# A change to a kernel

A Trainium2 kernel in raw Bass. Each change is traced through the code before it is run; then its result is given, and at the end why.

## The inputs

From the reference program:

~~~python
D_MODEL = 1024
BATCH = 1
SEQ = 256
DEPTH = 1
D_MIX = D_MODEL
SC_WIDTH = D_MIX // 4
SC_GROUPS = 4
SC_KERNEL = 3
GDN_WIDTH = D_MIX // 2
GDN_HEADS = 4
GDN_HEAD_DIM = GDN_WIDTH // GDN_HEADS
GDN_CONV = 4
GDN_CHUNK = 64
SB_WIDTH = D_MIX - SC_WIDTH - GDN_WIDTH
SB_HEADS = 4
SB_HEAD_DIM = SB_WIDTH // SB_HEADS
SB_BLOCK = 128
D_FF = 256 * ((8 * D_MODEL // 3 + 255) // 256)
FFN_CONV = 3
NORM_EPS = 1e-6
SPLIT_SIZES = (SC_WIDTH, SC_WIDTH, SC_WIDTH,
               GDN_WIDTH, GDN_WIDTH, GDN_WIDTH, GDN_WIDTH, GDN_HEADS, GDN_HEADS,
               SB_WIDTH, SB_WIDTH, SB_WIDTH)
D_IN_PROJ = 3 * SC_WIDTH + 4 * GDN_WIDTH + 2 * GDN_HEADS + 3 * SB_WIDTH
HEAD_DIM = 64
N_DIFF_HEADS = D_MODEL // 256
DIFF_WIDTH = N_DIFF_HEADS * 2 * HEAD_DIM
N_NAT_HEADS = D_MODEL // 128
NAT_WIDTH = N_NAT_HEADS * HEAD_DIM
MIX_WIDTH = DIFF_WIDTH + NAT_WIDTH
GRID_W = 64
NAT_KH_MAX = 8
NAT_KW = 16
Q_BLOCK = 128
N_EXPERTS = 32
TOP_K = 4
D_FF_EXPERT = D_MODEL
MOE_BLOCK = 128
def setup_inputs(seed=0):
    out = dict(first_inputs(seed))
    for name, value in second_inputs(seed + 1).items():
        if name != "x":
            out[name + "_2"] = value
    return out
def setup_inputs(seed=0):
    import zlib
    import numpy as np
    out = dict(_drawn_inputs(seed))
    spreads = {}
    factors = {'g_post_mix_2': 2.681,
     'lam_k2_2': 8.0,
     'g_subln_2': 2.942,
     'nat_rpb_2': 5.052,
     'g_post_ffn_2': 8.0,
     'b1_2': 8.0,
     'b2_2': 8.0}
    for name, (base, spread) in spreads.items():
        noise = np.random.default_rng([zlib.crc32(name.encode()), seed]).standard_normal(out[name].shape)
        drawn = base * np.exp(spread * noise) if base else spread * noise
        out[name] = __import__('jax').numpy.asarray(drawn.astype(out[name].dtype))
    for name, factor in factors.items():
        out[name] = (out[name] * factor).astype(out[name].dtype)
    return out
~~~

## The kernel

This version passes the check below. Parts that the changes do not touch are left out, as marked.

~~~python
from contextlib import ExitStack
import numpy as np
import concourse.bass as bass
from concourse import mybir
F32 = mybir.dt.float32
I32 = mybir.dt.int32
BF16 = mybir.dt.bfloat16
F32R = mybir.dt.float32r
ALU = mybir.AluOpType
ACT = mybir.ActivationFunctionType
AX_X = mybir.AxisListType.X
P = 128
D = 1024
L = 256
KC = D // P
T = L // P
DFF = 2816
# ... lines 18 to 21 left out
NE = 32
# ... lines 23 to 26 left out
NPIECE = 4096
PIN, PADA, PMO, PUP, PDN, PIN2, POUT = 7, 12, 2, 11, 6, 6, 2
FIRST = dict(inp=0)
# ... lines 30 to 36 left out
NSLOT1, NLOW, NSLOT = 4, 8, 9
# ... lines 38 to 51 left out
NVEC = _at
def first_block_and_moe(nc, consts, vecs, stream, bada, rows, natb, w1, w2, b1, b2, x, out):
    ctx = ExitStack()
    with ctx:
# ... lines 56 to 60 left out
        flat = ctx.enter_context(nc.psum_tensor("acc", [P, 8 * 512], F32))
        sems = {}
        def S(name):
            if name not in sems:
                sems[name] = ctx.enter_context(nc.semaphore(name))
            return sems[name]
# ... lines 67 to 84 left out
        def at(off, n):
            assert off >= LOW or off + n <= LOW
            return low[:, off:off + n] if off < LOW else high_part[:, off - LOW:off - LOW + n]
# ... lines 88 to 91 left out
        ring = three(at(0, NLOW * NPIECE), NLOW)
        WORK = NSLOT1 * NPIECE
# ... lines 94 to 96 left out
        HT = three(at(base + 4096, 2048), KC)
        YT = three(at(base + 6144, 2048), KC)
        CST, VEC = base + 8192, base + 8192 + NCONST
        BC = VEC + NVEC
        EX = BC + 3072
        assert TOTAL - EX >= 5632 + 150
        WFIN, G1B, G2B = (at(BC + 1024 * i, 1024) for i in range(3))
        def const(name):
            o, w = CO[name]
            return at(CST + o, w)
        def vec(name):
            o, w = VO[name]
            return at(VEC + o, w)
        ident, ones, before, after = const("ident"), const("ones"), const("before"), const("after")
        upto, same = const("upto"), const("same")
        level = three(const("level"), 6)
        def W(i, n=1024):
            return at(WORK + 1024 * i, n)
# ... lines 115 to 127 left out
        MODC = small(32)
        GW1, GW2 = small(8), small(8)
# ... lines 130 to 132 left out
        KT, QT, VT, GZ, ABC, BBC, EG, DT, MLT, ATM, XI, XIT, KB, KD, VB, WT = (W(i) for i in range(16))
# ... lines 134 to 138 left out
        SB1 = at(base + 4096, 768)
        SB2 = at(base + 4096 + 768, 768)
        MODR = at(base + 2048, 1536)
        SCREP = at(base + 4096 + 1536, 256)
# ... lines 143 to 149 stand in the diff
        DO = W(13)
        DSQ = W(14)
        DRS = W(15)
        def r32(name, off, n):
            return nc.alloc_sbuf_tensor_at(name, [P, n], F32R, offset=mem_at + 4 * off)[:, :]
        HI = [r32(f"w_hi{i}", WORK + 8192 + NPIECE * i, NPIECE) for i in range(2)]
        LO = [r32(f"w_lo{s}", NPIECE * s, NPIECE) for s in range(NSLOT1)]
        XHI, XLO = three(r32("x_hi", base + 6144, 2048), KC), three(r32("x_lo", base + 4096, 2048), KC)
        GTHI, GTLO = r32("gt_hi", WORK, 22 * L), r32("gt_lo", EX, 22 * L)
        WAB = [r32("ab_hi", EX, 64), r32("ab_lo", EX + 64, 64)]
        SPLIT = [n for part, count in (("inp", PIN), ("up", PUP), ("dn", PDN), ("in2", PIN2))
                 for n in range(FIRST[part], FIRST[part] + count)]
# ... lines 162 to 170 stand in the diff
            return at(tmp[0] - n, n)
        LG, MASK, EE, GATE, PM = (three(temp(64), T) for _ in range(5))
# ... lines 173 to 177 left out
        B2 = at(tmp[0], 1024)
        GLU, LIN, SIG, HID, AT = (temp(256) for _ in range(5))
# ... lines 180 to 185 left out
        slot_base = [len([n for n in range(NSTREAM) if n % NSLOT1 == s]) if s < NSLOT1 else 0 for s in range(NSLOT)]
        ESTEP = 3
        EPIECES = 6 * ESTEP
        NTURN = NE // ESTEP
        assert EPIECES % NSLOT == 0
# ... lines 191 to 196 stand in the diff
            eng.wait_ge(S(f"slot{n % NSLOT1}_loaded"), 16 * taken(n))
            return ring[:, n % NSLOT1, :]
        def used(n):
            for part, one, ends in (("out", "out_k", "out_done"), ("in2", "proj2", None), ("dn", "down_k", "down_done"),
                                    ("up", "up", None), ("mo", "mo_k", "mo_done"), ("ada", "ada", None), ("inp", "proj", None)):
                if n >= FIRST[part]:
                    j = n - FIRST[part]
                    if part in ("inp", "in2"):
                        return S(one), 2 * j + 2
                    if part == "ada":
                        return S(one), j // 4 + 1
                    if part == "up":
                        return S(one), j + 1
                    last = {"mo": PMO, "dn": PDN, "out": POUT}[part] - 1
                    return (S(ends), 4) if j == last else (S(one), j + 1)
        @block.sync
        def _(sp):
            sp.dma_start(at(base, 2048), x).then_inc(S("x_in"), 16)
            sp.dma_start(at(CST, NCONST), consts).then_inc(S("const_in"), 16)
            sp.dma_start(at(VEC, NVEC), vecs).then_inc(S("vec_in"), 16)
            def load(n):
                if n >= NSLOT1:
                    sp.wait_ge(*used(n - NSLOT1))
                sp.dma_start(ring[:, n % NSLOT1, :], stream[n]).then_inc(S(f"slot{n % NSLOT1}_loaded"), 16)
            for n in range(FIRST["ada"]):
                load(n)
            sp.dma_start(at(BC, 3072), rows).then_inc(S("rows_in"), 16)
            sp.wait_ge(S("xT"), 4)
# ... lines 225 to 236 stand in the diff
                sp.dma_start(slot_of(n), src.rearrange("a p n -> (a p) n"))\
                  .then_inc(S(f"slot{n % NSLOT}_loaded"), 16)
            early = [s for s in range(NSLOT1) if (s - NSTREAM) % NSLOT1 < NSLOT1 - POUT]
            for n in early + list(range(NSLOT1, NLOW)) + [s for s in range(NSLOT1) if s not in early]:
                if n < NSLOT1:
                    sp.wait_ge(*used(NSTREAM - NSLOT1 + (n - NSTREAM) % NSLOT1))
                elif n == NSLOT1:
                    sp.wait_ge(*step("y_diff"))
# ... lines 245 to 251 stand in the diff
            with sp.Fori(0, NTURN) as i:
                for j in range(EPIECES):
                    sp.wait_ge(S("wused"), EPIECES * i + j + 1)
                    expert_piece(i, NSLOT + j)
            for n in range(NSLOT + NTURN * EPIECES, NE * 6):
                sp.wait_ge(S("wused"), n - NSLOT + 1)
                expert_piece(0, n)
            for t in range(T):
                sp.wait_ge(S("x5"), t + 1)
                sp.dma_start(out[:, 1024 * t:1024 * t + 1024], X[:, t, :]).then_inc(S("stored"), 16)
            sp.wait_ge(S("stored"), 32)
        def pe_norm(i):
            pe = nc.tensor
            pe.wait_ge(S("xn"), T * i)
            if i == 1:
                pe.wait_ge(S("const_in"), 16)
            for k in range(KC):
                for t in range(T):
                    o = 512 * (k // 2) + 256 * (k % 2) + 128 * t
                    last = nc.tensor.transpose(flat[:, o:o + 128], XN[:, t, 128 * k:128 * k + 128], ident)
# ... lines 272 to 279 stand in the diff
                for t in range(T):
                    for h in range(2):
                        last = nc.tensor.matmul(bank(first_bank + 2 * t + h), lhs[:, k, 128 * t:128 * t + 128],
                                                wp[:, 1024 * (k % 4) + 512 * h:1024 * (k % 4) + 512 * h + 512],
                                                start=(k == 0), stop=(k == nk - 1))
                        if k == nk - 1:
# ... lines 286 to 292 stand in the diff
            def one(o, cols, t, w, x, **flags):
# ... lines 294 to 304 stand in the diff
            nc.tensor.wait_ge(S("lo_ready"), i + 1)
            lasts = []
            for o, cols, t in regions:
                for k in range(KC):
                    last = one(o, cols, t, wl, xh, start=False, stop=(k == KC - 1), skip_group_check=True)
                lasts.append(last)
            return lasts
        def conv_free(eng, g):
            if g < 6:
                eng.wait_ge(S("gconv_done"), g + 1)
            elif g < 9:
                eng.wait_ge(S("proj_act"), g - 5)
            elif g == 9:
                eng.wait_ge(*step("sc_prod"))
            else:
                eng.wait_ge(S("proj_act"), g - 6)
        @block.tensor
        def _(pe):
            mm = nc.tensor.matmul
            pe_norm(1)
            for j in range(PIN):
                regions = []
# ... lines 327 to 535 left out
            pe.wait_ge(S("gtb_in"), 2)
            pe.wait_ge(*step("y_sc"))
# ... lines 538 to 547 stand in the diff
                    pe.wait_ge(S("fconv_done"), 2 * (j - 1))
                up(j, i0 + j, LO[(FIRST["up"] + j) % NSLOT1], HI[(i0 + j) % 2], norm=2 if j == 0 else None)
# ... lines 550 to 564 stand in the diff
                            for h in range(2):
                                o = 1024 * (k % 4) + 512 * h
                                last = mm(bank(2 * t + h), g[:, k, 128 * t:128 * t + 128], wh[:, o:o + 512],
                                          start=(k == 0 and g is gh), stop=False)
                last.then_inc(S("hi_used"), 1)
                pe.wait_ge(S("lo_ready"), i + 1)
                for t in range(T):
                    for h in range(2):
                        for k in ks:
                            o = 1024 * (k % 4) + 512 * h
                            last = mm(bank(2 * t + h), gh[:, k, 128 * t:128 * t + 128], wl[:, o:o + 512],
                                      start=False, stop=(k == 2 * PUP - 1))
                        if j == PDN - 1:
                            last.then_inc(S("down_done"), 1)
# ... lines 579 to 581 left out
            for j in range(PIN2):
                n = FIRST["in2"] + j
                i = SPLIT.index(n)
                regions = []
# ... lines 586 to 595 left out
                lasts[len(lasts) // 2 - 1].then_inc(S("proj2"), 1)
                lasts[-1].then_inc(S("proj2"), 1)
# ... lines 598 to 678 left out
            for i, a in enumerate((PM, GATE)):
# ... lines 680 to 690 left out
                o = 2048 + 128 + NPMAX * t
                last = mm(flat[:, o:o + NPMAX], GTT[0:32, 128 * t:128 * t + 128], OH[0:32], start=True, stop=True)
# ... lines 693 to 699 stand in the diff
                       start=True, stop=False, skip_group_check=True)
            def gather():
# ... lines 702 to 749 left out
            def one_pass(p, loaded, release):
# ... lines 751 to 767 left out
                last.then_inc(S("at"), 1)
# ... lines 769 to 779 left out
            def expert(i, j):
                def loaded(r):
                    n = 6 * j + r
                    s = n % NSLOT
                    pe.wait_ge(S(f"slot{s}_loaded"), 16 * (EPIECES // NSLOT) * i + 16 * (slot_base[s] + n // NSLOT + 1))
                    return slot_of(n)
                first = pe.value_load(passes[0:1, bass.ds(ESTEP * i + j, 1)], min_val=0, max_val=NPMAX - 1)
                more = pe.value_load(passes[0:1, bass.ds(ESTEP * i + j + NE, 1)], min_val=0, max_val=L // CAP - 1)
# ... lines 788 to 794 left out
            for j in range(NE - NTURN * ESTEP):
                expert(NTURN, j)
            n_passes = pe.value_load(passes[0:1, 64:65], min_val=NE, max_val=NPMAX - 1)
            pe.wait_ge(S("y_in"), n_passes + 1)
            pe.wait_ge(S("sgt_in"), n_passes + 1)
# ... lines 800 to 831 stand in the diff
                n[0] += 1
                ins.then_inc(S(name), 1)
                eng.wait_ge(S(name), n[0])
            return link
        def act_square(i):
            a = nc.scalar
            if i == 1:
                a.wait_ge(S("x_in"), 16)
            else:
# ... lines 841 to 879 stand in the diff
            v.reciprocal(mean, mean).then_inc(S("rinv"), 1)
# ... lines 881 to 906 stand in the diff
                    for c in range(2):
                        ch = 2 * pp + c
# ... lines 909 to 914 stand in the diff
            for j in range(3):
# ... lines 916 to 921 stand in the diff
            f(SCB, bank(2), ACT.Copy).then_inc(S("proj_act"), 1)
            a.wait_ge(S("proj"), 12)
            f(SBQ, bank(3), ACT.Copy, scale=0.125).then_inc(S("proj_act"), 1)
            a.wait_ge(S("proj"), 13)
            f(SBK, bank(0), ACT.Copy).then_inc(S("proj_act"), 1)
            a.wait_ge(S("proj"), 14)
            f(SBV, bank(1), ACT.Copy).then_inc(S("proj_act"), 1)
            link(f(silc, vec("c"), ACT.Silu))
            a.wait_ge(S("gu"), 3)
            link(f(v8, v8, ACT.Exp, scale=-1.0))
            f(v8, v8, ACT.Ln, bias=1.0).then_inc(S("gl"), 1)
            f(ea4, vec("alog"), ACT.Exp).then_inc(S("gl"), 1)
            f(e8, e8, ACT.Exp, scale=-1.0).then_inc(S("gl"), 1)
# ... lines 935 to 940 left out
            f(OT, OT, ACT.Sqrt, scale=1.0 / P).then_inc(S("l2s"), 1)
# ... lines 942 to 950 left out
            for m in range(M8):
                last = f(KD[:, 128 * m:128 * m + 128], flat[:, 3072 + 128 * m:3072 + 128 * m + 128], ACT.Copy,
                         scale=EGL[:, m:m + 1])
            last.then_inc(S("krow_in"), 1)
            for l in range(6):
# ... lines 956 to 958 left out
                f(YL[:, 0:512], bank(0), ACT.Copy).then_inc(S("yl_act"), 1)
            a.wait_ge(*step("w"))
            f(WT, bank(2, 2), ACT.Copy).then_inc(*signal("wt_in"))
            for n in range(1, NCH):
                a.wait_ge(S("qs"), n)
                o3 = OS.rearrange("p (h c) -> p h c", h=NH)[:, :, 64 * n:64 * n + 64]
                f(o3, flat[:, 2560:2816].rearrange("p (h c) -> p h c", h=NH), ACT.Copy).then_inc(S("os"), 1)
# ... lines 966 to 969 left out
            for hp in range(2):
# ... lines 971 to 975 left out
                link(f(SB1, SB1, ACT.Exp, scale=-1.0))
                f(SB1, SB1, ACT.Ln, bias=1.0).then_inc(S("sb_ln"), 1)
                a.wait_ge(S("sb_lb"), hp + 1)
                f(SB2, SB2, ACT.Exp).then_inc(S("sb_exp"), 1)
                a.wait_ge(S("sb_o"), hp + 1)
# ... lines 981 to 987 stand in the diff
                o = 2048 + 1024 * (j % 2)
                uc = (UC, UC2)[j % 2]
                if j >= 2:
                    a.wait_ge(S("gt"), j - 1)
                for c in range(4):
# ... lines 993 to 1007 stand in the diff
            a.wait_ge(*step("lams"))
            f(lam2[:, 2:4], flat[:, 0:2], ACT.Exp).then_inc(*signal("elam"))
            def probs(u):
                s = three(SC[u % 2], T)
                a.wait_ge(S("nmax"), u + 1)
                for t in range(T):
                    last = f(s[:, t, :], s[:, t, :], ACT.Exp, bias=nmx[:, 2 * (u % 2) + t:2 * (u % 2) + t + 1],
                             accum_out=sme[:, 2 * (u % 2) + t:2 * (u % 2) + t + 1])
                    last.then_inc(S("probs"), 1)
            def evac(v):
# ... lines 1018 to 1020 left out
                f(PT[v % 2], bank(2 + v % 2), ACT.Copy).then_inc(S("pt"), 1)
# ... lines 1022 to 1032 left out
            f(DO, bank(4, 2), ACT.Copy).then_inc(*signal("do"))
            f(YT[:, 4:8, :], three(bank(6, 2), 4), ACT.Copy).then_inc(*signal("y_nat"))
# ... lines 1035 to 1041 left out
            a.wait_ge(S("rinv"), NORMS.index("m") + 1)
# ... lines 1043 to 1047 left out
            f(H2R[:, 1, :], bank(2, 2), ACT.Copy).then_inc(S("h2r_in"), 1)
            a.wait_ge(S("h"), 1)
            f(XG.rearrange("p a b -> p (a b)"), flat[:, 3584:3840], ACT.Copy).then_inc(S("xg"), 1)
            a.wait_ge(*step("cum_in"))
            n_passes = a.value_load(passes[0:1, 64:65], min_val=NE, max_val=NPMAX - 1)
            with a.Fori(0, n_passes) as p:
                a.wait_ge(S("glu"), p + 1)
                f(SIG, GLU, ACT.Sigmoid, scale=1.702).then_inc(S("sig"), 1)
                a.wait_ge(S("sgtp"), p + 1)
                a.wait_ge(S("scat"), p + 1)
                f(SGT, flat[:, 3584:3840], ACT.Copy).then_inc(S("sgt_in"), 1)
                a.wait_ge(S("at"), p + 1)
                f(AT, flat[:, 2560:2816], ACT.Copy).then_inc(S("at_in"), 1)
                a.wait_ge(S("h"), p + 2)
                f(XG.rearrange("p a b -> p (a b)"), flat[:, 3584:3840], ACT.Copy).then_inc(S("xg"), 1)
                a.wait_ge(S("w2"), p + 1)
                f(YS, flat[:, 3072:3328], ACT.Copy).then_inc(S("y_in"), 1)
# ... lines 1065 to 1069 left out
            a.wait_ge(S("rinv"), NORMS.index("e") + 1)
            f(rstd, mean, ACT.Sqrt).then_inc(S("rstd"), 1)
        @block.vector
        def _(v):
# ... lines 1074 to 1088 stand in the diff
                    for tap in (2, 1, 0):
                        sh = 3 - tap
                        for c in range(2):
                            ch = 2 * pp + c
                            o = 512 * (g % 4) + 256 * c
                            d = dst[:, L * ch + sh:L * ch + L]
                            last = stt(d, flat[:, o:o + 256 - sh], gconv[:, 4 * j + ch, tap:tap + 1], d, ALU.mult, ALU.add)
                            if tap:
# ... lines 1097 to 1104 stand in the diff
            ab = flat[:, 2048:2064].rearrange("p (t c) -> p t c", t=T)
            v.wait_ge(*step("ab_done"))
            link(tt(three(u8, T), ab[:, :, 0:4], vec("dtb").unsqueeze(1).broadcast_to([P, T, 4]), ALU.add))
            link(v.tensor_copy(three(e8, T), ab[:, :, 4:8]))
# ... lines 1109 to 1112 left out
            stt(three(A8, T), three(u8, T), -1.0, ea4.unsqueeze(1).broadcast_to([P, T, 4]), ALU.mult, ALU.mult).then_inc(*signal("a8"))
# ... lines 1114 to 1116 left out
            v.tensor_copy(three(ABC, M8), A8.unsqueeze(2).broadcast_to([P, M8, P])).then_inc(S("abc"), 1)
            v.tensor_copy(three(BBC, M8), BET.unsqueeze(2).broadcast_to([P, M8, P])).then_inc(S("abc"), 1)
            v.wait_ge(S("act_chain"), 1)
            v.wait_ge(S("proj"), 14)
            v.tensor_copy(three(SCREP, KC), silc.unsqueeze(2).broadcast_to([P, KC, 32])).then_inc(*signal("screp"))
# ... lines 1122 to 1126 left out
            for i in range(2):
# ... lines 1128 to 1131 left out
                if i == 0:
# ... lines 1133 to 1136 left out
                    tt(EGL, GLAST, GCOL, ALU.subtract).then_inc(*signal("egl_d"))
# ... lines 1138 to 1158 left out
            tt(three(ATM, M8), three(ATM, M8), upto.unsqueeze(1).broadcast_to([P, M8, P]), ALU.mult).then_inc(*signal("atm"))
# ... lines 1160 to 1175 left out
            def cross(l):
                tt(three(CL, M8), three(MLT, M8), level[:, l, :].unsqueeze(1).broadcast_to([P, M8, P]), ALU.mult).then_inc(S("cl"), 1)
# ... lines 1178 to 1195 left out
            for tap in (2, 1, 0):
                sh = 2 - tap
# ... lines 1198 to 1247 left out
            for hp in range(2):
# ... lines 1249 to 1258 left out
                if hp == 0:
                    v.wait_ge(*step("modc"))
                    link(v.tensor_copy(MODC, flat[:, 3584:3616]))
                    link(stt(GW1, MODC[:, 8:16], 1.0, vec("pre_mix"), ALU.add, ALU.mult))
                    link(stt(GW2, MODC[:, 24:32], 1.0, vec("pre_ffn"), ALU.add, ALU.mult))
# ... lines 1264 to 1267 left out
            def residual(done, signal, n):
                for t in range(T):
                    for h in range(2):
                        v.wait_ge(S(done), 2 * t + h + 1)
                        last = tt(X[:, t, 512 * h:512 * h + 512], X[:, t, 512 * h:512 * h + 512], bank(2 * t + h), ALU.add)
# ... lines 1273 to 1285 stand in the diff
                    sh = 2 - tap
                    for c in range(4):
                        last = stt(uc[:, 256 * c + sh:256 * c + 256], flat[:, o + 256 * c:o + 256 * c + 256 - sh],
# ... lines 1289 to 1300 stand in the diff
            v.reciprocal(mean, mean).then_inc(S("rinv"), 1)
            v.wait_ge(S("rstd"), NORMS.index("f") + 1)
            for t in range(T):
# ... lines 1304 to 1313 stand in the diff
            link(tt(nlam, lam2[:, 3:4], lam2[:, 2:3], ALU.subtract))
            ts(nlam, nlam, -0.2, None, ALU.add).then_inc(*signal("nlam"))
            v.wait_ge(*step("nlam"))
            def softmax(u):
# ... lines 1318 to 1325 left out
                if u < 8:
                    slope = 2.0 ** (-8.0 * (u // 2 + 1) / NH)
                    stt(s, const("dist"), -slope, z, ALU.mult, ALU.add).then_inc(S("sc_in"), 1)
                else:
                    v.wait_ge(S("window"), 1)
                    tt(s, NB[:, 512 * (u - 8):512 * (u - 8) + 512], z, ALU.add).then_inc(S("sc_in"), 1)
# ... lines 1332 to 1364 left out
            link(ts(DO, DO, vec("subln"), 1.0 - 0.2, ALU.mult, ALU.mult))
            v.wait_ge(*step("drstd"))
            tt(YT[:, 0:4, :], three(DO, NH), three(DRS, NH), ALU.mult).then_inc(*signal("y_diff"))
            def gated(which, ready, gate, signal):
                v.wait_ge(S("ssq"), SQUARES[which])
                s4 = ssq.rearrange("p (t h) -> p t h", t=T)
                link(tt(mean.unsqueeze(2), s4[:, :, 0:1], s4[:, :, 1:2], ALU.add))
                link(ts(mean, mean, 1.0 / D, EPS, ALU.mult, ALU.add))
                v.reciprocal(mean, mean).then_inc(S("rinv"), 1)
                v.wait_ge(S("rstd"), NORMS.index(which) + 1)
                for t in range(T):
                    for h in range(2):
                        hs = slice(512 * h, 512 * h + 512)
                        link(stt(XN[:, t, hs], bank(2 * t + h), rstd[:, t:t + 1], gate[:, hs], ALU.mult, ALU.mult))
# ... lines 1379 to 1386 stand in the diff
            link(tt(LG, three(flat[:, 2048:2112], T), vec("brt").unsqueeze(1).broadcast_to([P, T, NE]), ALU.add))
            link(v.tensor_copy(LX[:, :, 0:32], LG))
# ... lines 1389 to 1394 left out
            tt(EE, LG, V8[:, :, 0:1].broadcast_to([P, T, NE]), ALU.subtract).then_inc(*signal("lgs"))
# ... lines 1396 to 1400 left out
            tt(GATE, EE, GSUM.unsqueeze(2).broadcast_to([P, T, NE]), ALU.mult).then_inc(S("gate"), 1)
# ... lines 1402 to 1434 left out
            slot = const("slot")
# ... lines 1436 to 1439 left out
            def select_gated(p):
                v.tensor_copy(OHB[0:3 * NE, :], OH[0:3 * NE, bass.ds(p, 1)].broadcast_to([3 * NE, CAP])).then_inc(S("ohb"), 1)
# ... lines 1442 to 1497 left out
def _layout(inputs):
# ... lines 1499 to 1501 left out
    vec = np.zeros((P, NVEC), np.float32)
# ... lines 1503 to 1532 left out
    up = g["w_ffn_up"][0].reshape(D, 2, PUP, 256).transpose(0, 2, 1, 3).reshape(D, 2 * DFF)
# ... lines 1534 to 1544 left out
    nb = g["nat_rpb_2"][0][:, dr[:, None, :, None], dc[None, :, None, :]].reshape(8, T, P, L)
    w1 = g["w1_2"][0].reshape(NE, 4, 2, P, 4, 256, 2).transpose(0, 1, 3, 2, 4, 6, 5).reshape(NE * 4, P, NPIECE)
    w2 = g["w2_2"][0].reshape(NE, 2, 4, P, 1024).transpose(0, 1, 3, 2, 4).reshape(NE * 2, P, NPIECE)
    b1 = g["b1_2"][0].reshape(NE, 4, 256, 2).transpose(0, 1, 3, 2).reshape(NE, 2048)
# ... lines 1549 to 1566 left out
~~~

## The check

Each version is built for the chip and then run in the instruction-level simulator with its race detector on. The run must end, and the outputs must be finite and agree with the reference within bounds. A version can fail by a data race, a semaphore race, a deadlock, NaN or inf, wrong values, a read of memory that it has not written, or a refusal by the build. The simulator fills memory that was never written with NaN and refuses most reads of bytes that still belong to an earlier tile.

## Change 1, to the kernel above

~~~diff
--- before.py
+++ after.py
@@ -143,7 +143,7 @@
         UC = W(6)
         UC2 = W(7)
         DQ, DK, NQ, NK, DV, NV = (W(i) for i in range(6))
-        NB = W(6, 4096)
+        NB = at(EX, 4096)
         SC = [W(10, 512), at(WORK + 10240 + 512, 512)]
         PA = [W(11, 512), at(WORK + 11 * 1024 + 512, 512)]
         PT = [W(12, 512), at(WORK + 12 * 1024 + 512, 512)]
@@ -162,9 +162,10 @@
         def slot_of(n):
             s = n % NSLOT
             return ring[:, s, :] if s < NLOW else at(base + 4096, NPIECE)
-        B1P = at(EX, 1024).bitcast(BF16)
-        B1 = at(EX + 2048, 2048)
-        tmp = [EX + 1024, EX + 5632]
+        B1P = at(EX + 4608, 1024).bitcast(BF16)
+        B1 = W(6, 2048)
+        B1PARTS = 5
+        tmp = [EX, EX + 4608]
         def temp(n):
             tmp[0] += n
             assert tmp[0] <= tmp[1]
@@ -191,6 +192,14 @@
         block = ctx.enter_context(nc.Block())
         def taken(n, slots=NSLOT1):
             return n // slots + 1
+        I_UP = SPLIT.index(FIRST["up"])
+        def wait_hi(eng, i, past_up=None):
+            past_up = i > I_UP if past_up is None else past_up
+            if not past_up and i in (0, I_UP):
+                eng.wait_ge(S("hi_dve"), (0, I_UP).index(i) + 1)
+            else:
+                eng.wait_ge(S("hi_act"), i - 1 if past_up else i)
+        IN_ORDER, X_ORDER = (0, 1, 2, 3), (0, 2, 1, 3)
         UPEEL = 3
         assert (FIRST["up"] + UPEEL) % NSLOT1 == 0 and (PUP - UPEEL) % NSLOT1 == 0
         def piece(eng, n):
@@ -225,12 +234,13 @@
             sp.dma_start(MODR, bada).then_inc(S("bada_in"), 16)
             for n in range(FIRST["ada"], FIRST["in2"] + 4):
                 load(n)
+            sp.wait_ge(S("down_done"), 4)
+            sp.dma_start(NB, natb).then_inc(S("natb_in"), 16)
+            sp.wait_ge(S("gt"), PUP)
+            for part in range(3):
+                sp.dma_start(B1[NE * part:NE * part + NE, :], b1).then_inc(S("b1_in"), 16)
             for n in range(FIRST["in2"] + 4, NSTREAM):
                 load(n)
-            sp.wait_ge(S("proj2"), 2 * PIN2)
-            sp.dma_start(NB, natb).then_inc(S("natb_in"), 16)
-            for part in range(3):
-                sp.dma_start(B1[NE * part:NE * part + NE, :], b1).then_inc(S("b1_in"), 16)
             def expert_piece(i, n):
                 e, r = divmod(n, 6)
                 src = w1[bass.ds(4 * ESTEP * i + 4 * e + r, 1)] if r < 4 else w2[bass.ds(2 * ESTEP * i + 2 * e + r - 4, 1)]
@@ -245,7 +255,7 @@
                     sp.wait_ge(*step("y_nat"))
                 expert_piece(0, n)
             sp.wait_ge(S("x4"), T)
-            sp.wait_ge(S("b1_parts"), 7)
+            sp.wait_ge(S("b1_parts"), B1PARTS)
             sp.dma_start(B2[0:NE, :], b2).then_inc(S("b_in"), 16)
             sp.wait_ge(S("h2r"), T)
             expert_piece(0, NLOW)
@@ -272,8 +282,8 @@
                 if k % 2:
                     last.then_inc(S("xT"), 1)
         def hT_ready(pe, i):
-            pe.wait_ge(S("hT_dve"), 2 * i)
-            pe.wait_ge(S("hT_act"), 2 * i)
+            pe.wait_ge(S("hT_dve"), 2 * (i - 2))
+            pe.wait_ge(S("hT_act"), 2 * (i - 2))
         def pe_rows(n0, nk, lhs, done, first_bank=0):
             for k in range(nk):
                 wp = piece(nc.tensor, n0 + k // 4)
@@ -286,7 +296,7 @@
                             last.then_inc(S(done), 1)
                 if k % 4 == 3 and k < nk - 1:
                     last.then_inc(S(done.replace("done", "k")), 1)
-        def split_columns(i, slot, hi, regions, norm=None):
+        def split_columns(i, slot, hi, regions, norm=None, past_up=None):
             first = [len(regions) == 2 or j % 2 == 0 for j in range(len(regions))]
             wh, wl = three(hi, KC), three(slot, KC)
             xh, xl = XHI, XLO
@@ -294,11 +304,11 @@
                 if t is None:
                     return nc.tensor.matmul(o, w[:, k, cols], x[:, k, :], **flags)
                 return nc.tensor.matmul(o, x[:, k, 128 * t:128 * t + 128], w[:, k, cols], **flags)
-            nc.tensor.wait_ge(S("hi_ready"), i + 1)
+            wait_hi(nc.tensor, i, past_up)
             for j, (o, cols, t) in enumerate(regions):
                 for k in range(KC):
                     if norm is not None and j == 0 and k % 2 == 0:
-                        nc.tensor.wait_ge(S("x_split"), 4 * (norm - 1) + k // 2 + 1)
+                        nc.tensor.wait_ge(S("x_split"), 4 * (norm - 1) + (X_ORDER if norm == 3 else IN_ORDER)[k // 2] + 1)
                     one(o, cols, t, wh, xh, start=(k == 0 and first[j]), stop=False, skip_group_check=True)
                     last = one(o, cols, t, wh, xl, start=False, stop=False, skip_group_check=True)
             last.then_inc(S("hi_used"), 1)
@@ -538,10 +548,10 @@
             pe.wait_ge(*step("y_gdn"))
             pe_rows(FIRST["mo"], KC, YT, "mo_done")
             pe_norm(2)
-            def up(j, i, slot, hi, norm=None):
+            def up(j, i, slot, hi, norm=None, past_up=None):
                 o = 512 * (4 + 2 * (j % 2))
                 regions = [(flat[:, o + 256 * c:o + 256 * c + 256], slice(128 * c, 128 * c + 128), None) for c in range(4)]
-                split_columns(i, slot, hi, regions, norm)[-1].then_inc(S("up"), 1)
+                split_columns(i, slot, hi, regions, norm, past_up)[-1].then_inc(S("up"), 1)
             i0 = SPLIT.index(FIRST["up"])
             for j in range(UPEEL):
                 if j >= 2:
@@ -550,15 +560,15 @@
             with pe.Fori(0, (PUP - UPEEL) // NSLOT1) as i:
                 for j in range(UPEEL, UPEEL + NSLOT1):
                     pe.wait_ge(S("fconv_done"), 8 * i + 2 * (j - 1))
-                    up(j, NSLOT1 * i + i0 + j, LO[(FIRST["up"] + j) % NSLOT1], HI[(i0 + j) % 2])
-            pe.wait_ge(S("gt"), PUP)
+                    up(j, NSLOT1 * i + i0 + j, LO[(FIRST["up"] + j) % NSLOT1], HI[(i0 + j) % 2], past_up=True)
             gh, gl = three(GTHI, 22), three(GTLO, 22)
             for j in range(PDN):
                 n = FIRST["dn"] + j
                 i = SPLIT.index(n)
                 wh, wl = HI[i % 2], LO[n % NSLOT1]
                 ks = range(4 * j, min(4 * j + 4, 2 * PUP))
-                pe.wait_ge(S("hi_ready"), i + 1)
+                pe.wait_ge(S("gt"), min(2 * j + 2, PUP))
+                wait_hi(pe, i)
                 for k in ks:
                     for t in range(T):
                         for g in (gh, gl):
@@ -693,7 +703,7 @@
             last.then_inc(*signal("pp"))
             pe.wait_ge(S("h2r_in"), 2)
             pe.wait_ge(S("b_in"), 16)
-            pe.wait_ge(S("b1_parts"), 7)
+            pe.wait_ge(S("b1_parts"), B1PARTS)
             for t in range(T):
                 for h in range(2):
                     mm(bank(2 * t + h), GTT[0:32, 128 * t:128 * t + 128], B2[0:32, 512 * h:512 * h + 512],
@@ -800,32 +810,6 @@
             scatter((0, 2), "scat_a")
             pe.wait_ge(S("scat_a"), n_passes + 1)
             scatter((1, 3), "scat")
-        @block.gpsimd
-        def _(g):
-            for i, n in enumerate(SPLIT):
-                slot = ring[:, n % NSLOT1, :]
-                g.wait_ge(S("hi_ready"), i + 1)
-                g.tensor_tensor(LO[n % NSLOT1], slot, HI[i % 2].bitcast(F32), ALU.subtract).then_inc(S("lo_ready"), 1)
-            nb = NB.rearrange("p (r w) -> p r w", w=64)
-            g.wait_ge(S("const_in"), 16)
-            g.wait_ge(S("natb_in"), 16)
-            g.tensor_tensor(nb, nb, const("window").unsqueeze(1).broadcast_to([P, 64, 64]), ALU.add).then_inc(S("window"), 1)
-            g.wait_ge(S("b1_in"), 48)
-            done = 0
-            def part(out, a, b=None):
-                nonlocal done
-                if b is None:
-                    g.tensor_copy(out, a).then_inc(S("b1_parts"), 1)
-                else:
-                    g.tensor_tensor(out, a, b, ALU.subtract).then_inc(S("b1_parts"), 1)
-                done += 1
-                g.wait_ge(S("b1_parts"), done)
-            blocks = [slice(NE * i, NE * i + NE) for i in range(3)]
-            part(B1P[0:3 * NE, :], B1[0:3 * NE, :])
-            for i in (1, 2):
-                for r in blocks[i:]:
-                    part(B1[r, :], B1[r, :], B1P[r, :])
-                    part(B1P[r, :], B1[r, :])
         def linked(eng, name):
             n = [0]
             def link(ins):
@@ -841,39 +825,44 @@
                 a.wait_ge(S(f"x{i}"), T)
             for t in range(T):
                 a.activation(XN[:, t, :], X[:, t, :], ACT.Square, accum_out=ssq[:, t:t + 1]).then_inc(S("ssq"), 1)
-        def act_norm(i, scale, shift=None):
+        def act_rstd(i):
             a = nc.scalar
             act_square(i)
             a.wait_ge(S("rinv"), NORMS.index(i) + 1)
             a.activation(rstd, mean, ACT.Sqrt).then_inc(S("rstd"), 1)
             a.wait_ge(S("vec_in"), 16)
+        def act_x_hi(i, scale):
+            a = nc.scalar
+            act_rstd(i)
+            for b in range(4):
+                a.wait_ge(S("xT"), 4 * (i - 1) + b + 1)
+                for k in (2 * b, 2 * b + 1):
+                    last = a.activation(XHI[:, k, :], flat[:, 256 * k:256 * k + 256], ACT.Copy, scale=scale[:, k:k + 1])
+                last.then_inc(S("x_hi"), 1)
+        def act_norm(i, scale, shift):
+            a = nc.scalar
+            act_rstd(i)
             for b in (1, 3):
                 a.wait_ge(S("xT"), 4 * (i - 1) + b + 1)
                 for k in (2 * b, 2 * b + 1):
-                    sh = 0.0 if shift is None else shift[:, k:k + 1]
                     last = a.activation(HT[:, k, :], flat[:, 256 * k:256 * k + 256], ACT.Identity,
-                                        bias=sh, scale=scale[:, k:k + 1])
+                                        bias=shift[:, k:k + 1], scale=scale[:, k:k + 1])
                 last.then_inc(S("hT_act"), 1)
-        def high(out, x):
-            return nc.vector.tensor_copy(out, x)
-        def split_hi(i):
-            v, n = nc.vector, SPLIT[i]
-            slot = piece(v, n)
+        def w_hi(eng, i):
+            n = SPLIT[i]
+            slot = piece(eng, n)
             if i >= 2:
-                v.wait_ge(S("hi_used"), i - 1)
-                v.wait_ge(S("lo_ready"), i - 1)
-            high(HI[i % 2], slot).then_inc(S("hi_ready"), 1)
-        def split_x(link, norm):
-            v = nc.vector
-            for b in range(4):
-                if b % 2:
-                    v.wait_ge(S("hT_act"), 2 * (norm - 1) + b // 2 + 1)
-                else:
-                    v.wait_ge(S("hT_dve"), 2 * (norm - 1) + b // 2 + 1)
-                x, hi = HT[:, 2 * b:2 * b + 2, :], XHI[:, 2 * b:2 * b + 2, :]
-                link(high(hi, x))
-                v.tensor_tensor(XLO[:, 2 * b:2 * b + 2, :], x, hi.bitcast(F32), ALU.subtract).then_inc(S("x_split"), 1)
-        def dve_norm(link, i, scale, shift=None, meanwhile=()):
+                eng.wait_ge(S("hi_used"), i - 1)
+                eng.wait_ge(S("lo_ready"), i - 1)
+            if eng is nc.vector:
+                eng.tensor_copy(HI[i % 2], slot).then_inc(S("hi_dve"), 1)
+            else:
+                eng.activation(HI[i % 2], slot, ACT.Copy).then_inc(S("hi_act"), 1)
+        def w_lo(i):
+            v, s = nc.vector, SPLIT[i] % NSLOT1
+            wait_hi(v, i)
+            v.tensor_tensor(LO[s], ring[:, s, :], HI[i % 2].bitcast(F32), ALU.subtract).then_inc(S("lo_ready"), 1)
+        def dve_rstd(link, i):
             v = nc.vector
             v.wait_ge(S("ssq"), SQUARES[i])
             link(v.tensor_scalar(mean, ssq[:, 0:2], 1.0 / D, EPS, ALU.mult, ALU.add))
@@ -881,26 +870,42 @@
             v.wait_ge(S("rstd"), NORMS.index(i) + 1)
             for t in range(T):
                 v.tensor_scalar(XN[:, t, :], X[:, t, :], rstd[:, t:t + 1], None, ALU.mult).then_inc(S("xn"), 1)
-            for j in meanwhile:
-                split_hi(j)
-            v.wait_ge(S("vec_in"), 16)
+        def dve_x_lo(i, scale):
+            v = nc.vector
+            for b in range(4):
+                v.wait_ge(S("x_hi"), 4 * (i - 1) + b + 1)
+                for k in (2 * b, 2 * b + 1):
+                    last = v.scalar_tensor_tensor(XLO[:, k, :], flat[:, 256 * k:256 * k + 256], scale[:, k:k + 1],
+                                                  XHI[:, k, :].bitcast(F32), ALU.mult, ALU.subtract)
+                last.then_inc(S("x_split"), 1)
+        def dve_hT(i, scale, shift):
+            v = nc.vector
             for b in (0, 2):
                 v.wait_ge(S("xT"), 4 * (i - 1) + b + 1)
                 for k in (2 * b, 2 * b + 1):
-                    if shift is None:
-                        last = v.tensor_scalar(HT[:, k, :], flat[:, 256 * k:256 * k + 256], scale[:, k:k + 1], None, ALU.mult)
-                    else:
-                        last = v.tensor_scalar(HT[:, k, :], flat[:, 256 * k:256 * k + 256], scale[:, k:k + 1],
-                                               shift[:, k:k + 1], ALU.mult, ALU.add)
+                    last = v.tensor_scalar(HT[:, k, :], flat[:, 256 * k:256 * k + 256], scale[:, k:k + 1],
+                                           shift[:, k:k + 1], ALU.mult, ALU.add)
                 last.then_inc(S("hT_dve"), 1)
+        def split_hT(link, i):
+            v = nc.vector
+            for b in (0, 2, 1, 3):
+                if b % 2:
+                    v.wait_ge(S("hT_act"), 2 * (i - 3) + b // 2 + 1)
+                else:
+                    v.wait_ge(S("hT_dve"), 2 * (i - 3) + b // 2 + 1)
+                x, hi = HT[:, 2 * b:2 * b + 2, :], XHI[:, 2 * b:2 * b + 2, :]
+                link(v.tensor_copy(hi, x))
+                v.tensor_tensor(XLO[:, 2 * b:2 * b + 2, :], x, hi.bitcast(F32), ALU.subtract).then_inc(S("x_split"), 1)
         @block.scalar
         def _(a):
             link = linked(a, "act_chain")
             f = a.activation
-            act_norm(1, vec("norm_mix"))
+            act_x_hi(1, vec("norm_mix"))
+            w_hi(a, 1)
             gconv = three(vec("gconv"), 12)
             for j in range(3):
                 dst = (KT, QT, VT)[j]
+                w_hi(a, j + 2)
                 for pp in range(2):
                     g = 2 * j + pp
                     a.wait_ge(S("proj"), g + 1)
@@ -909,6 +914,7 @@
                         last = f(dst[:, L * ch:L * ch + L], flat[:, 512 * (g % 4) + 256 * c:512 * (g % 4) + 256 * c + 256],
                                  ACT.Copy, scale=gconv[:, 4 * j + ch, 3:4])
                     last.then_inc(S("gconv_first"), 1)
+            w_hi(a, 5)
             for g in (6, 7):
                 a.wait_ge(S("proj"), g + 1)
                 f(GZ[:, 512 * (g - 6):512 * (g - 6) + 512], bank(g % 4), ACT.Silu).then_inc(S("proj_act"), 1)
@@ -916,6 +922,7 @@
                 dst = (KT, QT, VT)[j]
                 a.wait_ge(S("gconv_done"), 2 * j + 2)
                 f(dst, dst, ACT.Silu).then_inc(S("gsilu"), 1)
+            w_hi(a, 6)
             a.wait_ge(S("proj"), 9)
             f(SCP, bank(0), ACT.Copy).then_inc(S("proj_act"), 1)
             a.wait_ge(S("proj"), 11)
@@ -981,7 +988,9 @@
                 f(YT[:, 6 + hp, :], flat[:, 3072 + 256 * hp:3072 + 256 * hp + 256], ACT.Copy).then_inc(S("sb_y"), 1)
             a.wait_ge(S("sb_y"), 2)
             a.wait_ge(S("gtb_in"), 2)
-            act_norm(2, vec("norm_ffn"))
+            act_x_hi(2, vec("norm_ffn"))
+            i_up = SPLIT.index(FIRST["up"])
+            w_hi(a, i_up + 1)
             fc3 = three(vec("fconv"), PUP)
             for j in range(PUP):
                 a.wait_ge(S("up"), j + 1)
@@ -993,15 +1002,22 @@
                     last = f(uc[:, 256 * c:256 * c + 256], flat[:, o + 256 * c:o + 256 * c + 256], ACT.Copy,
                              scale=fc3[:, j, 3 * c + 2:3 * c + 3])
                 last.then_inc(S("fconv_first"), 1)
+                w_hi(a, i_up + j + 2)
                 a.wait_ge(S("fconv_done"), 2 * j + 2)
                 f(uc[:, 0:512], uc[:, 0:512], ACT.Silu).then_inc(S("usilu"), 1)
+            for j in range(2, PDN + 1):
+                w_hi(a, SPLIT.index(FIRST["dn"]) + j)
             a.wait_ge(S("xf"), T)
             for t in range(T):
                 f(XN[:, t, :], X[:, t, :], ACT.Square, accum_out=ssq[:, t:t + 1]).then_inc(S("ssq"), 1)
             a.wait_ge(S("rinv"), NORMS.index("f") + 1)
             f(rstd, mean, ACT.Sqrt).then_inc(S("rstd"), 1)
             act_norm(3, GW1, MODC[:, 0:8])
+            i_in2 = SPLIT.index(FIRST["in2"])
+            w_hi(a, i_in2 + 1)
             for g in range(12):
+                if g % 2 == 0 and g // 2 + 2 < PIN2:
+                    w_hi(a, i_in2 + g // 2 + 2)
                 a.wait_ge(S("proj2"), g + 1)
                 dst = (DQ, DK, NQ, NK, DV, NV)[g // 2][:, 512 * (g % 2):512 * (g % 2) + 512]
                 f(dst, bank(4 + g % 4), ACT.Copy, scale=0.125 if g // 2 in (0, 2) else 1.0).then_inc(S("proj2_in"), 1)
@@ -1074,15 +1090,16 @@
             link = linked(v, "dve_chain")
             tt, ts, stt = v.tensor_tensor, v.tensor_scalar, v.scalar_tensor_tensor
             v.wait_ge(S("vec_in"), 16)
-            link(high(WAB[0], vec("ab")))
+            link(v.tensor_copy(WAB[0], vec("ab")))
             tt(WAB[1], vec("ab"), WAB[0].bitcast(F32), ALU.subtract).then_inc(S("wab"), 2)
-            dve_norm(link, 1, vec("norm_mix"), meanwhile=(0,))
-            split_x(link, 1)
-            split_hi(1)
+            dve_rstd(link, 1)
+            w_hi(v, 0)
+            dve_x_lo(1, vec("norm_mix"))
+            w_lo(0)
+            w_lo(1)
             gconv = three(vec("gconv"), 12)
             for j in range(3):
                 dst = (KT, QT, VT)[j]
-                split_hi(j + 2)
                 for pp in range(2):
                     g = 2 * j + pp
                     v.wait_ge(S("gconv_first"), g + 1)
@@ -1097,8 +1114,9 @@
                                 link(last)
                     last.then_inc(S("gconv_done"), 1)
                     v.wait_ge(S("gconv_done"), g + 1)
-            split_hi(5)
-            split_hi(6)
+                w_lo(j + 2)
+            w_lo(5)
+            w_lo(6)
             v.wait_ge(S("proj"), 10)
             v.wait_ge(S("proj_act"), 3)
             tt(SCP, bank(1), SCP, ALU.mult).then_inc(*signal("sc_prod"))
@@ -1273,13 +1291,14 @@
                     last.then_inc(S(signal), 1)
             residual("mo_done", "x2", 1)
             i_up = SPLIT.index(FIRST["up"])
-            dve_norm(link, 2, vec("norm_ffn"), meanwhile=(i_up,))
-            split_x(link, 2)
-            split_hi(i_up + 1)
+            dve_rstd(link, 2)
+            w_hi(v, i_up)
+            dve_x_lo(2, vec("norm_ffn"))
+            w_lo(i_up)
+            w_lo(i_up + 1)
             fc3 = three(vec("fconv"), PUP)
             for j in range(PUP):
                 uc = (UC, UC2)[j % 2]
-                split_hi(i_up + j + 2)
                 v.wait_ge(S("fconv_first"), j + 1)
                 o = 2048 + 1024 * (j % 2)
                 for tap in (1, 0):
@@ -1289,12 +1308,13 @@
                                    fc3[:, j, 3 * c + tap:3 * c + tap + 1], uc[:, 256 * c + sh:256 * c + 256], ALU.mult, ALU.add)
                     last.then_inc(S("fconv_done"), 1)
                     v.wait_ge(S("fconv_done"), 2 * j + 2 - tap)
+                w_lo(i_up + j + 2)
                 v.wait_ge(S("usilu"), j + 1)
                 link(tt(uc[:, 0:512], uc[:, 0:512], uc[:, 512:1024], ALU.mult))
-                link(high(GTHI[:, 512 * j:512 * j + 512], uc[:, 0:512]))
+                link(v.tensor_copy(GTHI[:, 512 * j:512 * j + 512], uc[:, 0:512]))
                 tt(GTLO[:, 512 * j:512 * j + 512], uc[:, 0:512], GTHI[:, 512 * j:512 * j + 512].bitcast(F32), ALU.subtract).then_inc(S("gt"), 1)
             for j in range(2, PDN + 1):
-                split_hi(SPLIT.index(FIRST["dn"]) + j)
+                w_lo(SPLIT.index(FIRST["dn"]) + j)
             residual("down_done", "xf", 2)
             v.wait_ge(S("ssq"), SQUARES["f"])
             link(ts(mean, ssq[:, 0:2], 1.0 / D, EPS, ALU.mult, ALU.add))
@@ -1304,10 +1324,25 @@
                 stt(X[:, t, :], X[:, t, :], rstd[:, t:t + 1], WFIN, ALU.mult, ALU.mult).then_inc(S("x3"), 1)
             v.wait_ge(S("x3"), T)
             i_in2 = SPLIT.index(FIRST["in2"])
-            dve_norm(link, 3, GW1, MODC[:, 0:8], meanwhile=(i_in2 + 1,))
-            split_x(link, 3)
-            for j in range(2, PIN2):
-                split_hi(i_in2 + j)
+            dve_rstd(link, 3)
+            dve_hT(3, GW1, MODC[:, 0:8])
+            split_hT(link, 3)
+            w_lo(i_in2 + 1)
+            w_lo(i_in2 + 2)
+            w_lo(i_in2 + 3)
+            nb = NB.rearrange("p (r w) -> p r w", w=64)
+            v.wait_ge(S("natb_in"), 16)
+            tt(nb, nb, const("window").unsqueeze(1).broadcast_to([P, 64, 64]), ALU.add).then_inc(S("window"), 1)
+            w_lo(i_in2 + 4)
+            v.wait_ge(S("b1_in"), 48)
+            v.tensor_copy(B1P[0:3 * NE, :], B1[0:3 * NE, :]).then_inc(S("b1_parts"), 1)
+            v.wait_ge(S("b1_parts"), 1)
+            for i, n in ((1, 2 * NE), (2, NE)):
+                tt(B1[0:n, :], B1[0:n, :], B1P[0:n, :], ALU.subtract).then_inc(S("b1_parts"), 1)
+                v.wait_ge(S("b1_parts"), 2 * i)
+                v.tensor_copy(B1P[0:n, :], B1[0:n, :]).then_inc(S("b1_parts"), 1)
+                v.wait_ge(S("b1_parts"), 2 * i + 1)
+            w_lo(i_in2 + 5)
             lam = vec("lam")
             tt(lam2[0:64, 0:2], lam[0:64, 0:2], lam[0:64, 2:4], ALU.mult).then_inc(*signal("lamp"))
             v.wait_ge(*step("elam"))
@@ -1379,8 +1414,8 @@
                     tt(X[:, t, :], X[:, t, :], XN[:, t, :], ALU.add).then_inc(S(signal), 1)
             gated("m", None, G1B, "x4")
             v.wait_ge(S("x4"), T)
-            dve_norm(link, 4, GW2, MODC[:, 16:24])
-            v.wait_ge(S("b1_parts"), 7)
+            dve_rstd(link, 4)
+            dve_hT(4, GW2, MODC[:, 16:24])
             v.memset(IR[:, :, 4:8], -3.0e38)
             link(v.memset(LX[:, :, 32:36], -3.0e38))
             v.wait_ge(*step("lg"))
~~~

### Trace

1. Hunks in order.
 - `NB` moves from W(6..9) to EX..EX+4096. `B1` goes to W(6,2048), `B1P` to EX+4608, temps to EX..EX+4608.
 - `wait_hi` replaces `hi_ready` with `hi_dve` and `hi_act`.
 - SP loads `natb` and `b1` earlier. `B1PARTS` is 5.
 - `hT_ready` counts from norm 3, and `x_split` gets an order table.
 - The down loop waits on `gt` per piece.
 - The gpsimd block is removed. ACT makes the high halves (`w_hi`, `act_x_hi`) and DVE the low halves (`w_lo`, `dve_x_lo`), the window add and the b1 parts.

2. Memory in floats. GTLO is EX..EX+5632, NB ends at EX+4096, and B1P is EX+4608..5632. The temp window is still 4608 long, so its assert gives the same answer. Does NB land on GTLO while PE reads it? SP has `sp.wait_ge(S("down_done"), 4)`, and matmuls complete in order, so every GTLO read is over. B1P is written by DVE after its residual, which waits for the same count. `B2` spans 1024 from `tmp[0]`, and the following five temps of 256 are asserted to fit, so B2 ends below B1P.

3. Does B1 in W(6..7) hit live data? UC and UC2 are there. GTHI ends at WORK+5632, below 6144. HI starts at WORK+8192. The final UC read is the GTLO subtract that increments `gt`, and SP waits for 11. ACT's silu precedes it through `usilu`. In2 outputs fill only W(0..5). The next writer among the printed lines is expert slot 5, loaded after `y_diff`, which DVE signals after the b1 code.

4. Are temps written over NB too early? The `IR`/`LX` memsets follow the softmax on DVE, with `x4` waited between. The B2 DMA waits for `x4`, also raised by DVE after the softmax. The printed writers are ordered; the definitions of some temps are left out.

5. Indices of SPLIT: inp 0..6, up 7..17, dn 18..23, in2 24..29; I_UP = 7. ACT runs `w_hi` for 1, then 2,3,4, then 5, 6, 8, 9..19, 20..24, 25, 26..29. DVE runs 0 and 7. Piece 6 waits `hi_act` 6 and ACT has made 6. Piece 8 waits 7, which is the seventh. Piece 24 waits 23: 6 + 17 = 23. `w_lo` runs 0..29 in order, so `lo_ready` >= i+1 is right. Inside PE's Fori, `past_up=True` avoids a Python comparison on the loop value.

6. Deadlock, first phase. ACT `w_hi(2)` needs `hi_used` 1 and `lo_ready` 1. PE piece 0 needs DVE's `w_hi(0)` and x_split; DVE needs `x_hi` from ACT, made earlier. `w_hi(4)` needs PE piece 2's high part in banks 0 and 1, which needs gconv_done 2. DVE gives this from `gconv_first` 1 and 2, made in ACT's j=0 trip. It also needs `lo_ready` 3, DVE's `w_lo(2)` after those convolutions. `w_hi(5)` needs piece 3's high part, hence gconv_done 4, and `w_lo(3)`; both follow the j=1 trip. `w_hi(6)` needs piece 4's high part, gconv_done 6, already waited for in the silu loop, and `w_lo(4)`. No cycle.

7. Up loop, trip j: ACT takes the first tap, then `w_hi(i_up+j+2)` needing `w_lo(i_up+j)`, made two trips earlier, or up front for j=0 and 1. DVE convolves, then `w_lo(i_up+j+2)`, which needs only that `w_hi`. ACT's silu waits on the convolution, which precedes `w_lo`. The last trip, j=10, splits index 19, stream piece 33; its load waits for `up` 9. It closes.

8. Down: piece j reads k from 4j to 4j+3, but the last, j=5, only k 20 and 21. Each up trip writes two k values, so `gt` 2j+2 covers them: j=0 needs 2, j=4 needs 10, j=5 takes min(12,11)=11. Banks 0..3 were drained before x_split reached 8. ACT `w_hi(20)` needs piece 18's high part, which PE can finish once `gt` is 2.

9. In2 with the moved SP waits. Does `down_done` in front of later loads stall a piece needed for down? Stream numbers are dn 32..37, in2 38..43. `load(41)` already waits for piece 37, which is `down_done` 4, so nothing down needs is behind it. `w_hi(28)` at g=4 needs piece 42, loaded at proj2 2, and `lo_ready` 27 from `w_lo(26)`. `w_hi(29)` at g=6 needs `hi_used` 28, piece 43 at proj2 4, and `w_lo(27)`, which DVE runs before its natb wait. The natb and b1 loads await only finished phases.

10. PSUM collisions. Block b of the transposed x is bank b. ACT reads bank b, then increments `x_hi`; DVE then reads it while ACT is on b+1. Could PE overwrite bank 0 with projections during that? The first region waits on x_split 1 before k=0 and on all four by k=6, and each implies DVE is past that bank. Up uses banks 4..7.

11. Operands. The new `scalar_tensor_tensor` has one PSUM input, one SBUF input and a [P,1] scalar, as the Trainium skill's PSUM page permits for VectorE. XHI is f32r rounded by ACT from the scaled value; the residue subtracts the stored XHI, so the pair still reconstructs x. Copy with an AP scale already serves gconv. XHI shares YT's bytes: in norm 2, `xT` follows the mo matmuls on PE.

12. Norm 3 order: the split runs blocks 0,2,1,3. Block 1 is third and X_ORDER[1]=2 waits 8+3; block 2 waits 8+2. `split_hT` waits hT_dve 1,2 and hT_act 1,2. `hT_ready` for norm 4 waits 4, and two norms of two increments give 4. Norms 1 and 2 no longer write HT, and its bytes receive XLO there. Any call of `hT_ready` in left-out lines cannot be checked.

13. b1 parts: copy makes 1; i=1 makes 2 and 3; i=2 makes 4 and 5, matching the waits 2, 3, 4, 5. Rows 64..95 keep the high part, 32..63 the middle, 0..31 the low. The old order was reversed, but the selection uses all 96 rows as a sum, so swapping blocks is harmless provided OH repeats per block; its construction is left out. All operands start at partition 0.

14. Waits removed with gpsimd: `const_in`. DVE is behind it through PE's wait, `xT` and `x_hi`. `vec_in` is still waited for at DVE's start and in `act_rstd`. The same-engine chains for HI, XHI and NB each carry a wait.

15. No fault stands. The riskiest new access is the early natb DMA over GTLO, closed by `down_done` 4; next is ACT and DVE sharing the transpose banks, closed by `x_hi` per bank. The forecast is a pass, with residual doubt in unprinted uses of EX and `hT_ready`.

Verdict before the run: it passes the check (chance of passing: 86 in 100).

### Result

The version passed the check. It also gave the right result on a Trainium2 chip.

## Why change 1 passed

A near version failed with a semaphore race:

~~~text
SemaphoreRace: Activation (I-4937) increments semaphore 138:hi_ready from 1 to 2 and is not ordered after DVE (I-5497)'s wait for it >= 1, which can be met by DVE (I-5483) (incremented it to 1) and also by this update: on hardware the wait may pass after either.
~~~

From that version to this one (the hunks that bear on the fault; 2 others are left out):

~~~diff
--- before.py
+++ after.py
@@ -193,4 +193,11 @@
         def taken(n, slots=NSLOT1):
             return n // slots + 1
+        I_UP = SPLIT.index(FIRST["up"])
+        def wait_hi(eng, i, past_up=None):
+            past_up = i > I_UP if past_up is None else past_up
+            if not past_up and i in (0, I_UP):
+                eng.wait_ge(S("hi_dve"), (0, I_UP).index(i) + 1)
+            else:
+                eng.wait_ge(S("hi_act"), i - 1 if past_up else i)
         IN_ORDER, X_ORDER = (0, 1, 2, 3), (0, 2, 1, 3)
         UPEEL = 3
@@ -298,5 +305,5 @@
                     return nc.tensor.matmul(o, w[:, k, cols], x[:, k, :], **flags)
                 return nc.tensor.matmul(o, x[:, k, 128 * t:128 * t + 128], w[:, k, cols], **flags)
-            nc.tensor.wait_ge(S("hi_ready"), i + 1)
+            wait_hi(nc.tensor, i, past_up)
             for j, (o, cols, t) in enumerate(regions):
                 for k in range(KC):
@@ -554,5 +561,5 @@
                 for j in range(UPEEL, UPEEL + NSLOT1):
                     pe.wait_ge(S("fconv_done"), 8 * i + 2 * (j - 1))
-                    up(j, NSLOT1 * i + i0 + j, LO[(FIRST["up"] + j) % NSLOT1], HI[(i0 + j) % 2])
+                    up(j, NSLOT1 * i + i0 + j, LO[(FIRST["up"] + j) % NSLOT1], HI[(i0 + j) % 2], past_up=True)
             gh, gl = three(GTHI, 22), three(GTLO, 22)
             for j in range(PDN):
@@ -562,5 +569,5 @@
                 ks = range(4 * j, min(4 * j + 4, 2 * PUP))
                 pe.wait_ge(S("gt"), min(2 * j + 2, PUP))
-                pe.wait_ge(S("hi_ready"), i + 1)
+                wait_hi(pe, i)
                 for k in ks:
                     for t in range(T):
@@ -849,10 +856,10 @@
                 eng.wait_ge(S("lo_ready"), i - 1)
             if eng is nc.vector:
-                eng.tensor_copy(HI[i % 2], slot).then_inc(S("hi_ready"), 1)
+                eng.tensor_copy(HI[i % 2], slot).then_inc(S("hi_dve"), 1)
             else:
-                eng.activation(HI[i % 2], slot, ACT.Copy).then_inc(S("hi_ready"), 1)
+                eng.activation(HI[i % 2], slot, ACT.Copy).then_inc(S("hi_act"), 1)
         def w_lo(i):
             v, s = nc.vector, SPLIT[i] % NSLOT1
-            v.wait_ge(S("hi_ready"), i + 1)
+            wait_hi(v, i)
             v.tensor_tensor(LO[s], ring[:, s, :], HI[i % 2].bitcast(F32), ALU.subtract).then_inc(S("lo_ready"), 1)
         def dve_rstd(link, i):
~~~

The weak place is the shared production of the high halves: DVE makes pieces 0 and 7, ACT all the others. `w_hi` puts its `hi_used` and `lo_ready` waits under `if i >= 2`, so ACT's `w_hi(a, 1)` has nothing ordering it after the consumers' wait for piece 0, or after the DVE increment which that wait counts. Its waits before that (`rinv`, `xT`, the loaded slot) say nothing about `HI[0]`; ACT itself raises `x_hi`.

In the near version both engines incremented `hi_ready`. The message reports Activation taking it from 1 to 2, unordered with a DVE wait for >= 1 that DVE's own increment was to meet. That wait is likely `w_lo(0)`, and the update likely `w_hi(a, 1)`. A count of 1 did not say which half was ready. The rule comes from the message. Stale reads of `HI[0]` on the chip: not run.

The passing version gives each producer its own counter, `hi_dve` and `hi_act`, and `wait_hi` picks it by piece. The counts fit: piece 0 waits `hi_dve` 1 and piece 7 waits 2. Pieces 1 to 6 wait `hi_act` 1 to 6. From piece 8 on the wait is `i - 1`, since ACT skipped 0 and 7: piece 8 waits 7 and piece 29 waits 28. In PE's Fori, `past_up=True` selects that branch.

The trace in hindsight. The forecast was right. Step 5 decided it: its counts (6 for piece 6, 7 for piece 8, 6 + 17 = 23 for piece 24) recount correctly. It did not ask why two counters are needed, though, so the race that the near version met was never closed in words. Step 15 placed the main risk at the early natb DMA, which `down_done` 4 does order. Step 6 rested on unprinted region and bank assignments for the first projections; steps 4, 12 and 13 on unprinted temps, `hT_ready` callers and the rows of `OH`. The simulator pass settles those for that run, and the chip run gave the right result.

To carry over. When work counted by one semaphore is divided between two engines, check for each wait whether the other engine's increment could meet it, and if that increment is ordered neither after the wait nor after the increments that the wait counts, look for a separate counter per producer with recounted thresholds.
